# A change to a kernel

A Trainium2 kernel in Tile. Each change is traced through the code before it is run; then its result is given, and at the end why.

## The inputs

From the reference program:

~~~python
D_MODEL = 1024
BATCH = 1
SEQ = 4096
DEPTH = 1
CHUNK = 64
Q_BLOCK = 128
FOX_HEADS = 8
FOX_HEAD_DIM = 64
FOX_WIDTH = FOX_HEADS * FOX_HEAD_DIM
RET_HEADS = 4
RET_HEAD_DIM = 128
RET_WIDTH = RET_HEADS * RET_HEAD_DIM
D_MIX = FOX_WIDTH + RET_WIDTH
SPLIT_SIZES = [FOX_WIDTH, FOX_WIDTH, FOX_WIDTH, FOX_WIDTH, FOX_HEADS, RET_WIDTH, RET_WIDTH, RET_WIDTH, RET_WIDTH]
D_IN = sum(SPLIT_SIZES)
ROPE_BASE = 10000.0
NORM_EPS = 1e-6
GN_EPS = 1e-5
kernel_name = "hybrid_fox_retention_block"
_drawn_inputs = setup_inputs
def setup_inputs(seed: int = 0) -> dict:
    key = jax.random.key(seed)
    kx, kg1, kin, kfb, kout, kg2 = jax.random.split(key, 6)
    x = jax.random.normal(kx, (BATCH, SEQ, D_MODEL), jnp.float32)
    pre_norm_gain = 1.0 + 0.02 * jax.random.normal(kg1, (DEPTH, D_MODEL), jnp.float32)
    w_in = jax.random.normal(kin, (DEPTH, D_MODEL, D_IN), jnp.float32) * (D_MODEL ** -0.5)
    fox_forget_bias = jnp.linspace(1.0, 6.0, FOX_HEADS, dtype=jnp.float32)[None, :] + 0.01 * jax.random.normal(kfb, (DEPTH, FOX_HEADS), jnp.float32)
    w_out = jax.random.normal(kout, (DEPTH, D_MIX, D_MODEL), jnp.float32) * (D_MIX ** -0.5)
    post_norm_gain = 1.0 + 0.02 * jax.random.normal(kg2, (DEPTH, D_MODEL), jnp.float32)
    return {"x": x, "pre_norm_gain": pre_norm_gain, "w_in": w_in, "fox_forget_bias": fox_forget_bias, "w_out": w_out, "post_norm_gain": post_norm_gain}
def setup_inputs(seed=0):
    import zlib
    import numpy as np
    out = dict(_drawn_inputs(seed))
    spreads = {}
    factors = {}
    for name, (base, spread) in spreads.items():
        noise = np.random.default_rng([zlib.crc32(name.encode()), seed]).standard_normal(out[name].shape)
        drawn = base * np.exp(spread * noise) if base else spread * noise
        out[name] = __import__('jax').numpy.asarray(drawn.astype(out[name].dtype))
    for name, factor in factors.items():
        out[name] = (out[name] * factor).astype(out[name].dtype)
    return out
~~~

## The kernel

This version passes the check below.

~~~python
import math
from contextlib import ExitStack
import concourse.bass as bass
import concourse.tile as tile
from concourse import mybir
from concourse._compat import with_exitstack
F32 = mybir.dt.float32
F32R = mybir.dt.float32r
F16 = mybir.dt.float16
BF16 = mybir.dt.bfloat16
AF = mybir.ActivationFunctionType
ALU = mybir.AluOpType
AX = mybir.AxisListType
D = 1024
KT = 8
FH = 8
RH = 4
NEG = -1.0e30
NORM_EPS = 1e-6
GN_EPS = 1e-5
PSHIFT = 24.0
PASSES = ((0, 0), (0, 1), (1, 0))
COST_MM = 216.0
PLO_POOL = (1,)
@with_exitstack
def kernel_body(
    ctx: ExitStack,
    tc: tile.TileContext,
    x: bass.AP,
    pre_gain: bass.AP,
    w_in: bass.AP,
    fbias: bass.AP,
    w_out: bass.AP,
    post_gain: bass.AP,
    rope: bass.AP,
    cst: bass.AP,
    chunk_decay,
    out: bass.AP,
):
    nc = tc.nc
    S = x.shape[1]
    NT = S // 128
    NB = S // 512
    x2 = x[0]
    w2 = w_in[0]
    wo2 = w_out[0]
    out2 = out[0]
    KC = max(8, NB + 1)
    BUFS = dict(w=8, xt=8, kc=KC, vt=KC, s4=6, xq=4, lq=2, s2=8, z1=4, pf=2, ph=4, pl=4, sm=12, cc=2, st=4, pv=2, gen=2)
    sbp = ctx.enter_context(tc.tile_pool(name="sbp", bufs=1))
    psp = ctx.enter_context(tc.tile_pool(name="psp", bufs=1, space=bass.MemoryType.PSUM))
    drp = ctx.enter_context(tc.tile_pool(name="drp", bufs=1, space=bass.MemoryType.DRAM))
    cnt = [0]
    def SB(tag, shape, dt=F32):
        cnt[0] += 1
        return sbp.tile(shape, dt, tag=tag, name=f"{tag}_{cnt[0]}", bufs=BUFS.get(tag, 1))
    def PS(tag):
        cnt[0] += 1
        return psp.tile([128, 512], F32, tag=tag, name=f"{tag}_{cnt[0]}", bufs=BUFS[tag])
    def DR(name, shape, dt=F32):
        return drp.tile(shape, dt, tag=name, name=name)
    def f32(ap):
        return ap.bitcast(F32)
    def mm(o, lhsT, rhs, start, stop):
        nc.tensor.matmul(out=o, lhsT=lhsT, rhs=rhs, start=start, stop=stop, skip_group_check=True)
    def dma(o, i):
        nc.sync.dma_start(out=o, in_=i)
    chains = []
    def spawn(gen):
        if next(gen, None) is not None:
            chains.append(gen)
    def tick():
        for c in list(chains):
            if next(c, None) is None:
                chains.remove(c)
    done = set()
    def until(key):
        while key not in done:
            assert chains, key
            tick()
    def flush():
        while chains:
            tick()
    def tt(o, a, b, op):
        nc.vector.tensor_tensor(out=o, in0=a, in1=b, op=op)
    def ts(o, a, s1, s2, op0, op1):
        nc.vector.tensor_scalar(out=o, in0=a, scalar1=s1, scalar2=s2, op0=op0, op1=op1)
    def stt(o, a, s, b, op0, op1):
        nc.vector.scalar_tensor_tensor(out=o, in0=a, scalar=s, in1=b, op0=op0, op1=op1)
    XT = DR("XT", [NB, KT, 128, 2, 512])
    QL = [DR(f"QL{h}", [2, 64, S]) for h in range(FH)]
    KL = [DR(f"KL{h}", [2, 64, S]) for h in range(FH)]
    CK = DR("CK", [3, FH, S])
    ZO = DR("ZO", [3, 512])
    VD = [DR(f"VD{g}", [4, 128, NT, 129], F16) for g in range(2)]
    ZD = [DR(f"ZD{g}", [4, 128, NT, 64]) for g in range(2)]
    MX = [DR(f"MX{b}", [KT, 128, 4, 128]) for b in range(NB)]
    NC1 = 256 + RH * 128 + 2 * RH
    csb = SB("csb", [128, NC1])
    tri = csb[:, 0:128]
    idf = csb[:, 128:256]
    dpt = csb[:, 256 : 256 + RH * 128].rearrange("p (h i) -> p h i", h=RH)
    kdec = csb[:, 256 + RH * 128 : 256 + RH * 128 + RH]
    epsp = csb[:, 256 + RH * 128 + RH : NC1]
    idb = SB("idb", [128, 128], BF16)
    maskT = SB("maskT", [128, 128], BF16)
    maskM = SB("maskM", [128, 128], BF16)
    gain = SB("gain", [128, KT])
    fbb = SB("fbb", [128, FH])
    nhalf = SB("nhalf", [128, 4])
    vsc = [SB(f"vsc{g}", [128, 2]) for g in range(2)]
    state = [SB(f"state{h}", [128, 5, 128]) for h in range(2)]
    def setup():
        dma(gain, pre_gain[0].rearrange("(k p) -> p k", p=128))
        dma(csb, cst[:, 0:NC1])
    def setup2():
        dma(fbb, fbias[0:1, :].to_broadcast([128, FH]))
        nc.vector.memset(nhalf, -0.5)
        mk = SB("s2", [128, 2, 128])
        dma(mk, cst[:, NC1 : NC1 + 256].rearrange("p (a i) -> p a i", a=2))
        zo = SB("s2", [3, 512])
        nc.vector.memset(zo, 1.0)
        nc.vector.memset(zo[0:1], 0.0)
        dma(ZO, zo)
        on = SB("s2", [FH, 512])
        nc.vector.memset(on, 1.0)
        for b in range(NB):
            dma(CK[0, :, b * 512 : (b + 1) * 512], on)
        nc.vector.tensor_copy(out=idb, in_=idf)
        nc.vector.tensor_copy(out=maskT, in_=mk[:, 0, :])
        nc.vector.tensor_copy(out=maskM, in_=mk[:, 1, :])
    def w_raw(g, k):
        rows = slice(k * 128, (k + 1) * 128)
        raw = SB("s4", [128, 1024 + (FH if g == 0 else 0)])
        if g == 4:
            dma(raw, wo2[rows, :])
            return raw
        base = 0 if g < 2 else 2048 + FH
        src = w2[rows, base : base + 2048].rearrange("p (s c) -> p s c", s=4)[:, :, (g % 2) * 256 : (g % 2) * 256 + 256]
        if g == 0:
            dma(raw[:, 0:768].rearrange("p (s c) -> p s c", s=3), src[:, 0:3])
            dma(raw[:, 768:776], w2[rows, 2048 : 2048 + FH])
            dma(raw[:, 776:1032], src[:, 3])
        else:
            dma(raw.rearrange("p (s c) -> p s c", s=4), src)
        return raw
    def w_split(g, k, raw):
        wt = SB("w", [128, 2, 1024 + FH], F32R)
        n = raw.shape[1]
        hi, lo = wt[:, 0, 0:n], wt[:, 1, 0:n]
        if g == 4:
            nc.scalar.copy(out=hi, in_=raw)
            tt(lo, raw, f32(hi), ALU.subtract)
        else:
            gk = gain[:, k : k + 1]
            nc.scalar.activation(out=hi, in_=raw, func=AF.Copy, scale=gk)
            stt(lo, raw, gk, f32(hi), ALU.mult, ALU.subtract)
        return wt
    def v_scale(g, W):
        mk = SB("sm", [128, KT])
        for k in range(KT):
            nc.vector.tensor_reduce(out=mk[:, k : k + 1], in_=f32(W[k][:, 0, 512:768]), axis=AX.X, op=ALU.max, apply_absolute_value=True)
            if k + 1 < KT:
                yield 1
        m1 = SB("sm", [128, 1])
        nc.vector.tensor_reduce(out=m1, in_=mk, axis=AX.X, op=ALU.max)
        yield 1
        p = PS("gen")
        nc.tensor.transpose(p[0:1, 0:128], m1, idf)
        m2 = SB("sm", [1, 1])
        nc.vector.tensor_reduce(out=m2, in_=p[0:1, 0:128], axis=AX.X, op=ALU.max)
        yield 1
        ts(m2, m2, 1e-30, 1.0 / 32.0, ALU.max, ALU.mult)
        yield 1
        p2 = PS("gen")
        mm(p2[:, 0:1], tri[0:1, :], m2, True, True)
        yield 1
        nc.vector.tensor_copy(out=vsc[g][:, 1:2], in_=p2[:, 0:1])
        nc.vector.reciprocal(out=vsc[g][:, 0:1], in_=p2[:, 0:1])
        yield 1
        ts(vsc[g][:, 0:1], vsc[g][:, 0:1], 0.5, None, ALU.mult, ALU.bypass)
        done.add(("vsc", g))
    def a_load(b, n0, n1, tag="s4"):
        xs = []
        for t in range(n0, n1):
            xt_ = SB(tag, [128, D])
            dma(xt_, x2[b * 512 + t * 128 : b * 512 + (t + 1) * 128, :])
            xs.append(xt_)
        return xs
    def ptt(o, a, b, op):
        nc.gpsimd.tensor_tensor(out=o, in0=a, in1=b, op=op)
    def rstd_of(ss, n, scale, eps):
        v, r, a = (SB("sm", [128, 4])[:, 0:n] for _ in range(3))
        nc.gpsimd.tensor_scalar(out=v, in0=ss[:, 0:n], scalar1=scale, scalar2=eps, op0=ALU.mult, op1=ALU.add)
        ptt(r, v, nhalf[:, 0:n], ALU.pow)
        ptt(a, r, r, ALU.mult)
        ptt(a, a, v, ALU.mult)
        nc.gpsimd.tensor_scalar(out=a, in0=a, scalar1=-0.5, scalar2=1.5, op0=ALU.mult, op1=ALU.add)
        ptt(r, r, a, ALU.mult)
        return r
    def a_norm(xs, key):
        n = len(xs)
        ss = SB("sm", [128, 4])
        for t in range(n):
            junk = SB("s2", [128, D], BF16)
            nc.scalar.activation(out=junk, in_=xs[t], func=AF.Square, accum_out=ss[:, t : t + 1])
            yield 1
        r = rstd_of(ss, n, 1.0 / D, NORM_EPS)
        yield 1
        yield 1
        for t in range(n):
            ts(xs[t], xs[t], r[:, t : t + 1], None, ALU.mult, ALU.bypass)
            if t == n - 1:
                done.add(key)
            yield 1
    def split_bank(p, o):
        nc.scalar.copy(out=o[:, 0, :], in_=p)
        tt(o[:, 1, :], p, f32(o[:, 0, :]), ALU.subtract)
    def a_k(b, xs, t0, k, X):
        if t0 == 0:
            X.append(SB("kc" if b % 2 == 0 else "xt", [128, 2, 512], F32R))
        o = X[k]
        n = len(xs)
        until(("a", b, t0))
        p = PS("gen")
        for t in range(n):
            nc.tensor.transpose(p[:, t * 128 : (t + 1) * 128], xs[t][:, k * 128 : (k + 1) * 128], idf)
        sl = slice(t0 * 128, (t0 + n) * 128)
        nc.scalar.copy(out=o[:, 0, sl], in_=p[:, 0 : n * 128])
        yield 1
        tt(o[:, 1, sl], p[:, 0 : n * 128], f32(o[:, 0, sl]), ALU.subtract)
        if t0 + n == 4:
            done.add(("x", b, k))
            for _ in range(3):
                yield 1
            dma(XT[b, k], f32(o))
    def xt_load(b, k):
        o = SB("xt", [128, 2, 512], F32R)
        dma(f32(o), XT[b, k])
        return o
    def unit(outs, lhs, rhss):
        for k in range(KT):
            for i, (pw, px) in enumerate(PASSES):
                for o, r in zip(outs, rhss):
                    mm(o, lhs(k, pw, px), r(k, pw, px), k == 0 and i == 0, k == KT - 1 and i == 2)
            yield k
    def unit_T(W, X, col, p):
        return unit([p], lambda k, pw, px: W[k][:, pw, col : col + 128], [lambda k, pw, px: X[k][:, px, :]])
    def unit_N(W, X, t, cols, ps):
        return unit(
            ps,
            lambda k, pw, px: X[k][:, px, t * 128 : (t + 1) * 128],
            [lambda k, pw, px, c=c: W[k][:, pw, c[0] : c[1]] for c in cols],
        )
    def evac_qk(p, g, b, j):
        ih = 1 if j < 2 else 0
        if g == 0:
            hi, lo = SB("xq", [128, 512], F32R), SB("lq", [128, 512], F32R)
        else:
            st = SB("s4", [128, 2, 512], F32R)
            hi, lo = st[:, ih, :], st[:, 1 - ih, :]
        nc.scalar.copy(out=hi, in_=p)
        yield 1
        tt(lo, p, f32(hi), ALU.subtract)
        for _ in range(3):
            yield 1
        dst = QL if j < 2 else KL
        sl = slice(b * 512, (b + 1) * 512)
        for a in range(2):
            h = 4 * g + 2 * (j % 2) + a
            ps = slice(a * 64, (a + 1) * 64)
            if g == 0:
                dma(dst[h][ih, :, sl], f32(hi[ps]))
                dma(dst[h][1 - ih, :, sl], f32(lo[ps]))
            else:
                dma(dst[h][:, :, sl].rearrange("w p t -> p w t"), f32(st[ps]))
        stored.add((j, g, b))
    def fox_stage():
        vst = SB("s4", [128, 4, 4, 129], F16)
        nc.gpsimd.memset(vst[:, :, :, 64:65], 1.0)
        return vst, [None]
    def evac_vz(pv_, pz, g, b, t, vst, zst, pf_=None, ff=None):
        if t % 2 == 0:
            zst[0] = SB("s2", [128, 4, 2, 64])
        zs = zst[0]
        until(("vsc", g))
        f = vsc[g][:, 0:1]
        pvh = pv_.rearrange("p (h d) -> p h d", h=4)
        nc.scalar.activation(out=vst[:, :, t, 0:64], in_=pvh, func=AF.Copy, scale=f)
        th = SB("z1", [128, 256])
        nc.scalar.activation(out=th, in_=pz, func=AF.Tanh, scale=0.5)
        if pf_ is not None:
            tt(ff[:, t, :], pf_, fbb, ALU.add)
        yield 1
        stt(vst[:, :, t, 65:129], pvh, f, vst[:, :, t, 0:64], ALU.mult, ALU.subtract)
        stt(zs[:, :, t % 2, :], th.rearrange("p (h d) -> p h d", h=4), 1.0, pz.rearrange("p (h d) -> p h d", h=4), ALU.add, ALU.mult)
        for _ in range(3):
            yield 1
        if t % 2:
            dma(ZD[g][:, :, 4 * b + t - 1 : 4 * b + t + 1, :].rearrange("h p t d -> p h (t d)"), zs.rearrange("p h t d -> p h (t d)"))
        if t == 3:
            stored.add(("v", g, b))
            dma(VD[g][:, :, 4 * b : 4 * b + 4, :].rearrange("h p t d -> p h (t d)"), vst.rearrange("p h t d -> p h (t d)"))
    def forget_block(b, ff):
        n = 4 * FH
        f = ff.rearrange("p t h -> p (t h)")
        a = SB("sm", [128, n])
        e = SB("sm", [128, n])
        y = SB("sm", [128, n])
        q = SB("sm", [128, n])
        y2 = SB("sm", [128, n])
        yield 1
        yield 1
        stt(a, f, -1.0, f, ALU.mult, ALU.min)
        yield 1
        nc.scalar.activation(out=e, in_=a, func=AF.Exp)
        yield 1
        ts(y, e, 2.0, None, ALU.add, ALU.bypass)
        yield 1
        nc.vector.reciprocal(out=y, in_=y)
        yield 1
        tt(y, y, e, ALU.mult)
        yield 1
        tt(y2, y, y, ALU.mult)
        yield 1
        ts(q, y2, 1.0 / 17.0, None, ALU.mult, ALU.bypass)
        for c in (15.0, 13.0, 11.0, 9.0, 7.0, 5.0, 3.0):
            yield 1
            stt(q, q, 1.0 / c, y2, ALU.add, ALU.mult)
        yield 1
        stt(q, q, 1.0, y, ALU.add, ALU.mult)
        ts(a, f, 0.0, None, ALU.min, ALU.bypass)
        yield 1
        lf = SB("sm", [128, 4, FH])
        stt(lf.rearrange("p t h -> p (t h)"), q, -2.0, a, ALU.mult, ALU.add)
        yield 1
        yield 1
        p = PS("gen")
        for t in range(4):
            mm(p[0:FH, t * 128 : (t + 1) * 128], lf[:, t, :], tri, t == 0, t == 3)
        yield 1
        c = SB("s2", [FH, 512])
        carry = carries[-1]
        for t in range(4):
            sl = slice(t * 128, (t + 1) * 128)
            if t == 0 and carry is None:
                nc.vector.tensor_copy(out=c[:, sl], in_=p[0:FH, sl])
            else:
                prev = carry[:, 511:512] if t == 0 else c[:, t * 128 - 1 : t * 128]
                ts(c[:, sl], p[0:FH, sl], prev, None, ALU.add, ALU.bypass)
            yield 1
        carries.append(c)
        hi, lo = SB("s2", [FH, 512], F32R), SB("s2", [FH, 512], F32R)
        nc.scalar.activation(out=hi, in_=c, func=AF.Copy, scale=-8.0)
        yield 1
        stt(lo, c, -8.0, f32(hi), ALU.mult, ALU.subtract)
        for _ in range(3):
            yield 1
        dma(CK[1, :, b * 512 : (b + 1) * 512], f32(hi))
        dma(CK[2, :, b * 512 : (b + 1) * 512], f32(lo))
        stored.add(("c", b))
    carries = [None]
    stored = set()
    def phase_f0():
        setup()
        xs = a_load(0, 0, 4, "xt")
        raws = [w_raw(0, 0), w_raw(0, 1)]
        setup2()
        spawn(a_norm(xs, ("a", 0, 0)))
        flush()
        W = []
        X = []
        banks = [PS("st"), PS("st"), PS("st"), PS("st")]
        units = []
        vs = v_scale(0, W)
        for k in range(KT):
            W.append(w_split(0, k, raws[k]))
            if k + 2 < KT:
                raws.append(w_raw(0, k + 2))
            if k == KT - 2 and NB > 1:
                xa = a_load(1, 0, 2)
            spawn(a_k(0, xs, 0, k, X))
            tick()
            if k == 0:
                units = [unit_T(W, X, j * 128, banks[j]) for j in range(4)]
            until(("x", 0, k))
            for u in units:
                next(u)
            next(vs)
        chains.append(vs)
        for j in range(4):
            spawn(evac_qk(banks[j], 0, 0, j))
            tick()
        for b in range(NB):
            more = b + 1 < NB
            nX = []
            todo = []
            if more:
                if b:
                    xa = a_load(b + 1, 0, 2)
                xb = a_load(b + 1, 2, 4)
                todo = [(xa, 0, k) for k in range(KT)] + [(xb, 2, k) for k in range(KT)]
            ff = SB("sm", [128, 4, FH])
            ticks = [0 if b else 16]
            def f0_tick():
                ticks[0] += 1
                n = ticks[0]
                tick()
                if more:
                    if n == 9 or (b == 0 and n == 17):
                        spawn(a_norm(xa, ("a", b + 1, 0)))
                    if n == 18:
                        spawn(a_norm(xb, ("a", b + 1, 2)))
                    if n >= 28 and (n % 2 == 0 or b == 0) and todo:
                        xs, t0, k = todo.pop(0)
                        spawn(a_k(b + 1, xs, t0, k, nX))
            if b:
                for k in range(KT):
                    until(("x", b, k))
                for j in range(4):
                    p = PS("st")
                    for k in unit_T(W, X, j * 128, p):
                        f0_tick()
                    spawn(evac_qk(p, 0, b, j))
            vst, zst = fox_stage()
            if not more:
                flush()
                load_ready()
                for n in range(min(4, NB)):
                    load_x(n)
                for n in range(2):
                    load_lq(n)
            for t in range(4):
                pa = PS("st")
                pb = PS("pv")
                last = not more and t == 3
                for k in unit_N(W, X, t, ((512, 776), (776, 1032)), [pa[:, 0:264], pb[:, 0:256]]):
                    f0_tick()
                    if last:
                        f1.pre(k)
                spawn(evac_vz(pa[:, 0:256], pb[:, 0:256], 0, b, t, vst, zst, pa[:, 256:264], ff))
                if not more and t < 2:
                    for _ in max_tiles(t):
                        f0_tick()
            assert not todo
            spawn(forget_block(b, ff))
            X = nX
    class Group:
        def __init__(self, g):
            self.g = g
            self.W, self.X, self.raws = [], [], []
            self.done = 0
        def pre(self, k):
            self.raws.append(w_raw(self.g, k))
            if k >= 2:
                self.W.append(w_split(self.g, k - 2, self.raws[k - 2]))
            if self.g < 4:
                self.X.append(xt_load(0, k))
        def finish_pre(self):
            for k in (KT - 2, KT - 1):
                self.W.append(w_split(self.g, k, self.raws[k]))
    f1, r0, r1, og = Group(1), Group(2), Group(3), Group(4)
    nxt_group = {1: r0, 2: r1, 3: og}
    def group_blocks(G):
        X = G.X
        for b in range(NB):
            nX = []
            def hook(k, b=b, nX=nX):
                if b + 1 < NB:
                    nX.append(xt_load(b + 1, k))
                else:
                    nxt_group[G.g].pre(k)
            yield b, X, hook
            G.done = b + 1
            X = nX
    def fill_f1():
        G = f1
        G.finish_pre()
        W = G.W
        yield 20000.0
        for b, X, hook in group_blocks(G):
            for j in range(4):
                if b == 0 and j == 1:
                    spawn(v_scale(1, W))
                p = PS("gen")
                for k in unit_T(W, X, j * 128, p):
                    yield 3 * COST_MM
                spawn(evac_qk(p, 1, b, j))
            vst, zst = fox_stage()
            for t in range(4):
                p = PS("gen")
                for k in unit_N(W, X, t, ((512, 1024),), [p]):
                    if t == 3:
                        hook(k)
                    yield 3 * COST_MM
                spawn(evac_vz(p[:, 0:256], p[:, 256:512], 1, b, t, vst, zst))
    def rope_evac(p, rp, o, key):
        t2 = SB("s2", [128, 512])
        tt(o, p, rp[:, 0, :], ALU.mult)
        yield 1
        tt(t2[0:64], p[64:128], rp[0:64, 1, :], ALU.mult)
        yield 1
        tt(t2[64:128], p[0:64], rp[64:128, 1, :], ALU.mult)
        yield 1
        tt(o, o, t2, ALU.add)
        done.add(key)
    def group_norm(o, b, h, zz):
        o3 = o.rearrange("p (c i) -> p c i", c=4)
        mv = SB("sm", [128, 4, 2])
        bs = SB("sm", [128, 4, 6])
        yield 1
        for c in range(4):
            nc.vector.bn_stats(out=bs[:, c, :], in_=o3[:, c, :])
            if c % 2:
                yield 1
        for c in range(4):
            nc.vector.bn_aggr(out=mv[:, c, :], in_=bs[:, c, :])
        yield 1
        r = rstd_of(mv[:, :, 1], 4, 1.0, epsp[:, h : h + 1])
        for _ in range(3):
            yield 1
        for c in range(4):
            ts(o3[:, c, :], o3[:, c, :], mv[:, c, 0:1], r[:, c : c + 1], ALU.subtract, ALU.mult)
            if c % 2:
                yield 1
        stt(o3, o3, 0.5, zz, ALU.mult, ALU.mult)
        yield 1
        yield 1
        dma(MX[b][4 + h], o3)
    def retention(b, g, hh, qT, kT, vt, zt):
        h = 2 * (g - 2) + hh
        cd = chunk_decay[h]
        cs = [slice(c * 128, (c + 1) * 128) for c in range(4)]
        vh = slice(hh * 128, (hh + 1) * 128)
        until(("rope", g, b, hh))
        until(("rope", g, b, 2 + hh))
        pt = PS("gen")
        for c in range(4):
            nc.tensor.transpose(pt[:, cs[c]], kT[:, cs[c]], idf)
        yield 4 * 109
        kd = SB("s2", [128, 512])
        nc.scalar.activation(out=kd, in_=pt, func=AF.Copy, scale=kdec[:, h : h + 1])
        yield 0
        psc = PS("gen")
        for c in range(4):
            mm(psc[:, cs[c]], kT[:, cs[c]], qT[:, cs[c]], c == 0, c == 3)
        yield 4 * 218
        sT = SB("s2", [128, 512])
        tt(
            sT.rearrange("p (c i) -> p c i", c=4),
            psc.rearrange("p (c i) -> p c i", c=4),
            dpt[:, h : h + 1, :].to_broadcast([128, 4, 128]),
            ALU.mult,
        )
        yield 0
        pu = PS("gen")
        for c in range(4):
            mm(pu[:, cs[c]], kd[:, cs[c]], vt[:, c, vh], c == 0, c == 3)
        yield 4 * 218
        sa = state[hh]
        sl5 = [(4 * b + c) % 5 for c in range(5)]
        if b == 0:
            nc.vector.memset(sa[:, 0, :], 0.0)
        for c in range(4):
            stt(sa[:, sl5[c + 1], :], sa[:, sl5[c], :], cd, pu[:, cs[c]], ALU.mult, ALU.add)
        yield 0
        po = PS("gen")
        for c in range(4):
            mm(po[:, cs[c]], sT[:, cs[c]], vt[:, c, vh], c == 0, False)
            mm(po[:, cs[c]], qT[:, cs[c]], sa[:, sl5[c], :], False, c == 3)
        yield 8 * 218
        o = SB("s2", [128, 512])
        nc.scalar.copy(out=o, in_=po)
        spawn(group_norm(o, b, h, zt[:, :, vh]))
        yield 0
    def evac_r(p, t, vt, zt):
        nc.scalar.copy(out=vt[:, t, :], in_=p[:, 0:256])
        th = SB("z1", [128, 256])
        nc.scalar.activation(out=th, in_=p[:, 256:512], func=AF.Tanh, scale=0.5)
        yield 1
        stt(zt[:, t, :], th, 1.0, p[:, 256:512], ALU.add, ALU.mult)
    def fill_r(G):
        g = G.g
        G.finish_pre()
        W = G.W
        yield 10000.0
        rets = []
        fresh = [None]
        def pump(k):
            if k not in (3, 4, 6, 7) or (rets and rets[0] is fresh[0] and k < 6):
                return 0
            fresh[0] = None
            while rets:
                c = next(rets[0], None)
                if c is not None:
                    return c
                rets.pop(0)
            return 0
        for b, X, hook in group_blocks(G):
            vt = SB("s4", [128, 4, 256])
            zt = SB("s4", [128, 4, 256])
            for t in range(4):
                p = PS("gen")
                for k in unit_N(W, X, t, ((512, 1024),), [p]):
                    yield 3 * COST_MM + pump(k)
                spawn(evac_r(p, t, vt, zt))
                if t == 2:
                    rp = SB("s4", [128, 2, 512])
                    dma(rp, rope[b])
            for hh in range(2):
                qk = []
                for j in (hh, 2 + hh):
                    p = PS("gen")
                    for k in unit_T(W, X, j * 128, p):
                        if j == 3:
                            hook(k)
                        yield 3 * COST_MM + pump(k)
                    o = SB("s2", [128, 512])
                    spawn(rope_evac(p, rp, o, ("rope", g, b, j)))
                    qk.append(o)
                rets.append(retention(b, g, hh, qk[0], qk[1], vt, zt))
                fresh[0] = rets[-1]
        for _ in range(3):
            yield 1000.0
        while rets:
            yield 1000.0 + pump(6)
    items = [(h, qb) for h in range(FH) for qb in range(NB)]
    attn_done = {}
    chunks = {}
    chunk_list = [(h, c) for h in range(FH) for c in range(NB)]
    def is_stored(h, b):
        g = h // 4
        return all(x in stored for x in [("c", b), ("v", g, b)] + [(j, g, b) for j in range(4)])
    freed = [0]
    def load_ready():
        while cpos[0] < min(len(chunk_list), BUFS["kc"] + freed[0]) and is_stored(*chunk_list[cpos[0]]):
            load_chunk(*chunk_list[cpos[0]])
            cpos[0] += 1
    def get_chunk(h, c):
        while (h, c) not in chunks:
            if not is_stored(h, c):
                push(h)
            load_ready()
        return chunks[h, c]
    def load_chunk(h, c):
        kc = SB("kc", [128, 2, 512], F32R)
        sl = slice(c * 512, (c + 1) * 512)
        dma(f32(kc[:, 0, :]), KL[h].rearrange("w p t -> (w p) t")[:, sl])
        dma(f32(kc[0:3, 1, :]), CK[:, h, sl])
        dma(f32(kc[3:67, 1, :]), KL[h][0, :, sl])
        vt = SB("vt", [128, 4, 129], F16)
        dma(vt, VD[h // 4][h % 4, :, 4 * c : 4 * c + 4, :])
        chunks[h, c] = (kc, vt)
    xqs = {}
    lqs = {}
    def load_x(n):
        if n >= len(items):
            return
        h, qb = items[n]
        while not is_stored(h, qb):
            push(h)
        xq = SB("xq", [128, 512], F32R)
        sl = slice(qb * 512, (qb + 1) * 512)
        dma(f32(xq[0:3, :]), ZO)
        dma(f32(xq[3:67, :]), QL[h][1, :, sl])
        xqs[n] = xq
    def load_lq(n):
        if n >= len(items):
            return
        h, qb = items[n]
        lq = SB("lq", [128, 512], F32R)
        dma(f32(lq), QL[h].rearrange("w p t -> (w p) t")[:, qb * 512 : (qb + 1) * 512])
        z = SB("z1", [128, 4, 64])
        dma(z, ZD[h // 4][h % 4, :, 4 * qb : 4 * qb + 4, :])
        lqs[n] = (lq, z)
    def max_tiles(n):
        if n >= len(items):
            return
        h, qb = items[n]
        xq = xqs[n]
        mrow = SB("mrow", [128, 4, NB])
        for t in range(4):
            for c in range(qb + 1):
                kc, _ = get_chunk(h, c)
                diag = c == qb
                w = 128 * (t + 1) if diag else 512
                wm = max(w, 256)
                p = PS("st")
                mm(p[:, 0:wm], xq[0:67, t * 128 : (t + 1) * 128], kc[0:67, 1, 0:wm], True, not diag)
                if diag:
                    mm(p[:, w - 128 : w], idb, maskM, False, True)
                nc.vector.tensor_reduce(out=mrow[:, t, c : c + 1], in_=p[:, 0:w], axis=AX.X, op=ALU.max)
                yield 1
        spawn(max_row(n, xq, mrow, qb))
    def max_row(n, xq, mrow, qb):
        m4 = SB("sm", [128, 4])
        nc.vector.tensor_reduce(out=m4, in_=mrow[:, :, 0 : qb + 1], axis=AX.X, op=ALU.max, negate=True)
        for _ in range(5):
            yield 1
        p = PS("st")
        for t in range(4):
            nc.tensor.transpose(p[0:1, t * 128 : (t + 1) * 128], m4[:, t : t + 1], idf)
        yield 1
        ts(xq[0:1, :], p[0:1, :], PSHIFT, None, ALU.add, ALU.bypass)
        done.add(("m", n))
    def drain(gen):
        for _ in gen:
            pass
    cpos = [0]
    def attention():
        load_ready()
        for n in range(4):
            if n not in xqs:
                load_x(n)
        pvq = []
        LAG = 3
        def plo(kt):
            return nc.gpsimd.tensor_tensor if PLO_POOL[kt % len(PLO_POOL)] else nc.vector.tensor_tensor
        def emit_pv():
            it, kt, i, ph, pl, first, last = pvq.pop(0)
            h, qb = items[it["n"]]
            _, vt = chunks_use[it["n"], kt]
            if first:
                it["acc"] = [PS("pv"), PS("pv")]
            for t in range(max(0, i), 4):
                a = it["acc"][t // 2]
                o = (t % 2) * 256
                sl = slice(t * 128, (t + 1) * 128)
                v = vt[:, kt % 4, :]
                if first and t % 2 == 0:
                    mm(a[:, o : o + 129], ph[:, sl], v, True, False)
                    mm(a[:, o : o + 65], pl[:, sl], v[:, 0:65], False, i == t)
                else:
                    mm(a[:, o : o + 65], pl[:, sl], v[:, 0:65], False, False)
                    mm(a[:, o : o + 129], ph[:, sl], v, False, i == t)
            if qb == NB - 1 and kt % 4 == 3:
                freed[0] += 1
            load_ready()
            if i == 1 or last:
                b = 0 if i == 1 else 1
                if b == 0:
                    it["ac"] = SB("s2", [128, 4, 129])
                nc.scalar.copy(
                    out=it["ac"][:, 2 * b : 2 * b + 2, :],
                    in_=it["acc"][b].rearrange("p (t d) -> p t d", t=2)[:, :, 0:129],
                )
            if last:
                spawn(finish_item(it))
        def finish_item(it):
            h, qb = items[it["n"]]
            ac = it["ac"]
            z = it["z"]
            rec = SB("sm", [128, 4, 1])
            o = ac[:, :, 0:64]
            yield 1
            nc.vector.reciprocal(out=rec, in_=ac[:, :, 64:65])
            tt(o, o, ac[:, :, 65:129], ALU.add)
            yield 1
            ts(rec, rec, vsc[h // 4][:, 1:2], None, ALU.mult, ALU.bypass)
            tt(o, o, z, ALU.mult)
            yield 1
            tt(o, o, rec.to_broadcast([128, 4, 64]), ALU.mult)
            for _ in range(3):
                yield 1
            dma(MX[qb][h // 2][:, :, (h % 2) * 64 : (h % 2) * 64 + 64], o)
            attn_done[h, qb] = True
        chunks_use = {}
        for n, (h, qb) in enumerate(items):
            xq = xqs.pop(n)
            lq, z = lqs.pop(n)
            it = dict(n=n, z=z)
            until(("m", n))
            mg = max_tiles(n + 2)
            nm = 4 * (items[n + 2][1] + 1) + 1 if n + 2 < len(items) else 0
            steps = 4 * (qb + 1)
            em = 0
            for kt in range(steps):
                c, kk = kt // 4, kt % 4
                kc, vt = get_chunk(h, c)
                chunks_use[n, kt] = (kc, vt)
                i = kt - 4 * qb
                q0 = max(0, i) * 128
                qm = min(q0, 256)
                st = PS("st")
                mm(st[:, qm:512], kc[0:67, 1, kk * 128 : (kk + 1) * 128], xq[0:67, qm:512], True, False)
                mm(st[:, qm:512], kc[:, 0, kk * 128 : (kk + 1) * 128], lq[:, qm:512], False, i < 0)
                if i >= 0:
                    mm(st[:, q0 : q0 + 128], idb, maskT, False, True)
                pf = SB("pf", [128, 512])
                ph = SB("ph", [128, 512], F16)
                pl = SB("pl", [128, 512], F16)
                nc.scalar.activation(out=pf[:, q0:512], in_=st[:, q0:512], func=AF.Exp, scale=0.125)
                nc.scalar.activation(out=ph[:, q0:512], in_=st[:, q0:512], func=AF.Exp, scale=0.125)
                plo(kt)(out=pl[:, q0:512], in0=pf[:, q0:512], in1=ph[:, q0:512], op=ALU.subtract)
                pvq.append((it, kt, i, ph, pl, kt == 0, kt == steps - 1))
                tgt = (nm * (kt + 1)) // steps
                cost = 2 * (512 - qm) * 0.42 + (56 if i >= 0 else 0)
                while em < tgt:
                    em += 1
                    cost += 216 * (next(mg, None) or 0)
                if kt % 2 and len(pvq) > LAG:
                    for _ in range(2):
                        cost += 88 * (4 - max(0, pvq[0][2]))
                        emit_pv()
                yield cost
            drain(mg)
            load_x(n + 4)
            load_lq(n + 2)
        while pvq:
            emit_pv()
    def fill_o():
        G = og
        G.finish_pre()
        W = G.W
        gb = SB("s4", [128, D])
        dma(gb, post_gain[0:1, :].to_broadcast([128, D]))
        yield 10000.0
        banks = [0]
        def bank():
            banks[0] += 1
            return PS("gen" if attn_alive[0] else ("gen", "st", "st")[banks[0] % 3])
        def load_mx(n):
            mxt = SB("s4", [128, KT, 128])
            dma(mxt, MX[n // 4][:, :, n % 4, :].rearrange("e p d -> p e d"))
            mxs[n] = mxt
        def ready(n):
            return all((h, n // 4) in attn_done for h in range(FH))
        def fetch(n):
            while len(mxs) < 2 and mpos[0] < NT and mpos[0] <= n and ready(mpos[0]):
                load_mx(mpos[0])
                mpos[0] += 1
        mxs = {}
        mpos = [0]
        def prep(n):
            mxt = mxs.pop(n)
            X = []
            for half in range(2):
                p = bank()
                for e in range(4):
                    nc.tensor.transpose(p[:, e * 128 : (e + 1) * 128], mxt[:, half * 4 + e, :], idf)
                o = SB("xt", [128, 2, 512], F32R)
                split_bank(p, o)
                X += [o[:, :, e * 128 : (e + 1) * 128] for e in range(4)]
                yield 440
            Xs[n] = X
        def o_half(p, y, ss, hf, gb):
            junk = SB("s2", [128, 512], BF16)
            nc.scalar.activation(out=junk, in_=p, func=AF.Square, accum_out=ss[:, hf : hf + 1])
            tt(y[:, hf * 512 : (hf + 1) * 512], p, gb[:, hf * 512 : (hf + 1) * 512], ALU.mult)
            yield 1
        def o_final(y, ss, xr, r0_):
            yield 1
            ptt(ss[:, 2:3], ss[:, 0:1], ss[:, 1:2], ALU.add)
            r = rstd_of(ss[:, 2:3], 1, 1.0 / D, NORM_EPS)
            for _ in range(3):
                yield 1
            stt(y, y, r[:, 0:1], xr, ALU.mult, ALU.add)
            yield 1
            dma(out2[r0_ : r0_ + 128, :], y)
        Xs = {}
        for n in range(NT):
            if n not in Xs:
                while not ready(n):
                    yield -1
                flush()
                fetch(n)
                yield 4000.0
                yield from prep(n)
            r0_ = n * 128
            tag = "s4" if attn_alive[0] else "kc"
            xr = SB(tag, [128, D])
            dma(xr, x2[r0_ : r0_ + 128, :])
            y = SB(tag, [128, D])
            ss = SB("sm", [128, 4])
            X = Xs.pop(n)
            nxt = None
            for hf in range(2):
                p = bank()
                fetch(n + 2)
                if hf == 1 and n + 1 in mxs:
                    nxt = prep(n + 1)
                for k in unit(
                    [p],
                    lambda k, pw, px: X[k][:, px, :],
                    [lambda k, pw, px: W[k][:, pw, hf * 512 : (hf + 1) * 512]],
                ):
                    yield 3 * COST_MM
                    if nxt is not None and k in (1, 4):
                        yield next(nxt)
                spawn(o_half(p, y, ss, hf, gb))
            if nxt is not None:
                next(nxt, None)
            spawn(o_final(y, ss, xr, r0_))
        flush()
    attn_alive = [True]
    def fillers():
        yield from fill_f1()
        yield from fill_r(r0)
        yield from fill_r(r1)
        yield from fill_o()
    fg = fillers()
    alive = [True]
    def step_fill():
        try:
            tick()
            return next(fg)
        except StopIteration:
            alive[0] = False
            return -1
    def push(h):
        if h < 4 or not alive[0]:
            tick()
        else:
            step_fill()
    with tc.manual_schedule():
        phase_f0()
        RATIO = 1.18
        credit = 0.0
        for c in attention():
            tick()
            credit = min(credit + c * RATIO, 4000.0)
            while credit > 0 and alive[0]:
                u = step_fill()
                if u < 0:
                    break
                credit -= u
        attn_alive[0] = False
        flush()
        while alive[0]:
            if step_fill() < 0 and alive[0]:
                raise RuntimeError("the filler is blocked")
def _constants(S):
    import numpy as np
    half = 64
    f = np.float32
    inv = (f(1.0) / (f(10000.0) ** (np.arange(half, dtype=f) / f(half)))).astype(f)
    ang = (np.arange(S, dtype=f)[:, None] * inv[None, :]).astype(f)
    cos = np.cos(ang.astype(np.float64)).astype(f).T
    sin = np.sin(ang.astype(np.float64)).astype(f).T
    tab = np.stack([np.concatenate([cos, cos], 0), np.concatenate([-sin, sin], 0)], 0)
    rope = np.ascontiguousarray(tab.reshape(2, 128, S // 512, 512).transpose(2, 1, 0, 3))
    lg = np.log1p(-np.exp(np.linspace(math.log(1.0 / 32), math.log(1.0 / 512), RH)))
    dk = 128.0 ** -0.5
    i = np.arange(128)
    ii, jj = i[None, :], i[:, None]
    tri = (jj <= ii).astype(f)
    mT = np.where(jj > ii, f(NEG), f(0.0)).astype(f)
    parts = [tri, np.eye(128, dtype=f)]
    for h in range(RH):
        same = (ii // 64) == (jj // 64)
        earlier = (jj // 64) < (ii // 64)
        dist = np.where(same, np.abs(ii - jj), ii - jj)
        d = np.where(same | earlier, np.exp(lg[h] * dist), 0.0)
        parts.append((d * np.exp(-lg[h] * (ii + 1.0)) * dk).astype(f))
    parts.append(np.stack([np.exp(lg[h] * (127.0 - i)) * dk for h in range(RH)], 1).astype(f))
    parts.append(np.stack([GN_EPS * np.exp(-2.0 * lg[h] * (i + 1.0)) for h in range(RH)], 1).astype(f))
    parts += [mT, np.ascontiguousarray(mT.T)]
    cst = np.ascontiguousarray(np.concatenate(parts, 1))
    return rope, cst, [float(np.exp(lg[h] * 128.0)) for h in range(RH)]
_INS = ["x", "pre_norm_gain", "w_in", "fox_forget_bias", "w_out", "post_norm_gain"]
def kernel(**inputs):
    import numpy as _np
    import concourse.bacc as _bacc
    import concourse.tile as _tile
    from concourse import mybir as _mybir
    from concourse.bass_utils import run_bass_kernel_spmd as _run
    nc = _bacc.Bacc("TRN2", target_bir_lowering=False, num_devices=1, dynamic_dma_scratch_size=1024)
    arrays, args = {}, []
    shape = inputs["x"].shape
    rope, cst, decay = _constants(shape[1])
    named = [(n, inputs[n]) for n in _INS] + [("rope", rope), ("cst", cst)]
    for name, a in named:
        a = _np.ascontiguousarray(a)
        arrays[f"in_{name}_dram"] = a
        args.append(nc.dram_tensor(f"in_{name}_dram", a.shape, _mybir.dt.from_np(a.dtype), kind="ExternalInput").ap())
    out = nc.dram_tensor("out_0_dram", shape, _mybir.dt.from_np(_np.dtype("float32")), kind="ExternalOutput").ap()
    with _tile.TileContext(nc) as tc:
        kernel_body(tc, *args, decay, out)
    r = _run(nc, [arrays], core_ids=[0])
    return r.results[0]["out_0_dram"]
~~~

## The check

Each version is built for the chip and then run in the instruction-level simulator with its race detector on. The run must end, and the outputs must be finite and agree with the reference within bounds. A version can fail by a data race, a semaphore race, a deadlock, NaN or inf, wrong values, a read of memory that it has not written, or a refusal by the build. The simulator fills memory that was never written with NaN and refuses most reads of bytes that still belong to an earlier tile. Tile gives a tile its slot at its first write; tiles of one tag take their slots in the order in which the code first writes them, while other ready work may be reordered; a deadlock over slots is found when the kernel is built.

## Change 1, to the kernel above

~~~diff
--- before.py
+++ after.py
@@ -417,19 +417,18 @@
             if b:
                 for k in range(KT):
                     until(("x", b, k))
+                if not more and NB > 4:
+                    for n in range(4):
+                        load_x(n)
+                    load_ready()
+                    for n in range(2):
+                        load_lq(n)
                 for j in range(4):
                     p = PS("st")
                     for k in unit_T(W, X, j * 128, p):
                         f0_tick()
                     spawn(evac_qk(p, 0, b, j))
             vst, zst = fox_stage()
-            if not more:
-                flush()
-                load_ready()
-                for n in range(min(4, NB)):
-                    load_x(n)
-                for n in range(2):
-                    load_lq(n)
             for t in range(4):
                 pa = PS("st")
                 pb = PS("pv")
@@ -439,7 +438,7 @@
                     if last:
                         f1.pre(k)
                 spawn(evac_vz(pa[:, 0:256], pb[:, 0:256], 0, b, t, vst, zst, pa[:, 256:264], ff))
-                if not more and t < 2:
+                if not more and t < 2 and NB > 4:
                     for _ in max_tiles(t):
                         f0_tick()
             assert not todo
@@ -448,17 +447,30 @@
     class Group:
         def __init__(self, g):
             self.g = g
-            self.W, self.X, self.raws = [], [], []
-            self.done = 0
+            self.W, self.X = [], []
+            self.released = 0
         def pre(self, k):
-            self.raws.append(w_raw(self.g, k))
-            if k >= 2:
-                self.W.append(w_split(self.g, k - 2, self.raws[k - 2]))
+            if k == 0:
+                spawn(self.load())
+            self.released = k + 1
             if self.g < 4:
                 self.X.append(xt_load(0, k))
-        def finish_pre(self):
-            for k in (KT - 2, KT - 1):
-                self.W.append(w_split(self.g, k, self.raws[k]))
+        def load(self):
+            raws = [w_raw(self.g, k) for k in range(AHEAD)]
+            for _ in range(4):
+                yield 1
+            for k in range(KT):
+                while self.released <= k:
+                    yield 1
+                self.W.append(w_split(self.g, k, raws[k]))
+                if k + AHEAD < KT:
+                    raws.append(w_raw(self.g, k + AHEAD))
+                yield 1
+                yield 1
+        def wait(self):
+            while len(self.W) < KT:
+                yield 1500.0
+    AHEAD = 3
     f1, r0, r1, og = Group(1), Group(2), Group(3), Group(4)
     nxt_group = {1: r0, 2: r1, 3: og}
     def group_blocks(G):
@@ -471,13 +483,11 @@
                 else:
                     nxt_group[G.g].pre(k)
             yield b, X, hook
-            G.done = b + 1
             X = nX
     def fill_f1():
         G = f1
-        G.finish_pre()
+        yield from G.wait()
         W = G.W
-        yield 20000.0
         for b, X, hook in group_blocks(G):
             for j in range(4):
                 if b == 0 and j == 1:
@@ -581,9 +591,8 @@
         stt(zt[:, t, :], th, 1.0, p[:, 256:512], ALU.add, ALU.mult)
     def fill_r(G):
         g = G.g
-        G.finish_pre()
+        yield from G.wait()
         W = G.W
-        yield 10000.0
         rets = []
         fresh = [None]
         def pump(k):
@@ -712,6 +721,10 @@
         for n in range(4):
             if n not in xqs:
                 load_x(n)
+        if NB <= 4:
+            for n in range(2):
+                load_lq(n)
+                drain(max_tiles(n))
         pvq = []
         LAG = 3
         def plo(kt):
@@ -810,7 +823,7 @@
             emit_pv()
     def fill_o():
         G = og
-        G.finish_pre()
+        yield from G.wait()
         W = G.W
         gb = SB("s4", [128, D])
         dma(gb, post_gain[0:1, :].to_broadcast([128, D]))
~~~

### Trace

1. The diff, hunk by hunk.
   - `phase_f0`, last block: `load_x(0..3)` (tag `xq`), `load_ready()` (tags `kc`, `vt`) and `load_lq(0..1)` (tags `lq`, `z1`) move from after `fox_stage()` to before the four `unit_T` / `evac_qk` rounds. The `flush()` goes.
   - The `max_tiles` call gains `NB > 4`.
   - `Group`: `pre` now spawns a `load` generator (tags `s4`, `w`); `finish_pre` becomes `wait`; `AHEAD = 3`; `G.done` goes.
   - `fill_f1`, `fill_r` and `fill_o` use `yield from G.wait()`, and the fixed 20000 and 10000 yields go.
   - `attention` gains a branch for `NB <= 4`.

2. Constants. S = 4096, so NB = 8, NT = 32, KC = 9. `BUFS` gives `xq=4`, `lq=2`, `st=4`, `kc=9`, `s4=6`, `w=8`. `not more and NB > 4` holds at b = 7, and the `NB <= 4` branch in `attention` is dead.

3. Are the moved loads allowed to read their DRAM sources at b = 7? `load_x(n)` waits by `while not is_stored(h, qb): push(h)` for (0, n), n = 0..3. Those blocks' `stored.add` calls come many ticks before b = 7, as each later block ticks through 32 `unit_T` and 32 `unit_N` trips. `load_ready` is gated by `is_stored`, so chunk (0, 7) is not taken. The stores precede the loads in the code and Tile orders them as DRAM tiles. No stale read here.

4. Who else uses the tags of the moved loads? `evac_qk` has, for g == 0, `hi, lo = SB("xq", [128, 512], F32R), SB("lq", [128, 512], F32R)`. Thus `xq` and `lq` serve both as staging for Q/K stores and as the attention's query tiles. Before the change all 32 staging tiles (8 blocks × 4 j) were written before the first `load_x`; the order is now different.

5. The order of first writes on `xq` by hand. Blocks 0 to 6 make 28 staging tiles; each is released when its two `hi` DMAs finish, which needs nothing later. At b = 7 the new code writes xqs[0], xqs[1], xqs[2], xqs[3] by `dma(f32(xq[0:3, :]), ZO)`. That is four tiles for four slots. Then j = 0: `spawn(evac_qk(p, 0, 7, 0))` runs to the first yield at once, which allocates a fifth tile and emits `nc.scalar.copy(out=hi, in_=p)`. Its slot must come from the release of one of xqs[0..3].

6. When is xqs[0] released? A tile's release depends on all of its accessors. After its loads, those of xqs[0] are the `max_tiles(0)` matmuls (in the last block, after `evac_vz` of t = 0), the `ts(xq[0:1, :], ...)` in `max_row`, and the score matmul `mm(st[:, qm:512], kc[0:67, 1, ...], xq[0:67, qm:512], True, False)` in `attention()`, item 0. `attention()` begins after `phase_f0` returns. xqs[1], xqs[2] and xqs[3] have their score matmuls still later, so none of the four can be released inside the last block.

7. Can the machine get to those matmuls while the `hi` copy waits? Take the PSUM tag `st`, four banks. In block 7 the `unit_T` rounds take `p` for j = 0..3. The bank of j = 0 is read by `nc.scalar.copy(out=hi, in_=p)` and by `tt(lo, p, f32(hi), ALU.subtract)`. Next, `pa = PS("st")` for t = 0 takes a fifth bank and needs one of those four back. All four wait on their own `hi` copy, each in want of an `xq` slot. So the `unit_N` matmuls of t = 0 cannot start.

8. The cycle is then: the `unit_N` matmul into `pa` waits for an `st` bank; the bank waits for `evac_qk`'s copy; the copy waits for an `xq` slot; the slot waits for item 0's score matmul, which takes an `st` tile that the code writes after `pa`. Tiles of one tag are first written in code order, so the score's `st` tile cannot pass ahead of `pa`. Reordering of other ready work does not break this link.

9. Is there an independent exit, for instance a free bank outside these four? The four `st` slots are fully used by j = 0..3. ScalarE's queue is strict FIFO by the Trainium skill's TensorE page, so the Exp activations that attention needs also sit behind the blocked copy. That closes the cycle a second way.

10. The same test on `lq`: two slots, both taken by `load_lq(0)` and `load_lq(1)` before j = 0. `lo = SB("lq")` is first written by `tt(lo, ...)` and needs the release of lqs[0], whose last reader is `mm(st[:, qm:512], kc[:, 0, ...], lq[:, qm:512], False, i < 0)` in attention item 0. This is a second cycle of the same kind, needing only item 0.

11. Would the removed `flush()` have helped? It stood after the `evac_qk` spawns and emptied the chains; it freed nothing held by query tiles loaded earlier. Its absence is secondary: `get_chunk` and `load_x` still push until `is_stored`.

12. `kc` in the moved `load_ready`: block 6's `X` uses tag `kc` (8 tiles, 6 % 2 == 0) and block 7's uses `xt`. Block 6's readers are already emitted in `unit_N`, so chunk loads wait on earlier work only. This closes.

13. `Group.load`. `pre(0)` spawns it; `spawn` runs three `w_raw` calls on `s4`, then yields. `w_split(g, k)` waits for `self.released > k`, and `pre(k)` runs after the previous group's last matmuls on `W[k]` were emitted, so the eighth `w` slot order holds. About three raws live at once, as in the earlier two-behind pattern. `wait` yields 1500.0, and every `step_fill` ticks the chain first, so it advances. `AHEAD` is bound before `phase_f0()` runs. No fault found.

14. Ranking. The `xq` and `lq` cycles are certain for NB = 8 on every schedule, since they follow from slot counts and code order. No operand legality, space or uninitialised read problem is met earlier. The forecast is a deadlock over slots, expected to be found while the kernel is built, with block 7's `evac_qk` waiting for an `xq` slot held by the preloaded queries.

Verdict before the run: it deadlocks (chance of passing: 3 in 100).

### Result

The version deadlocked.

~~~text
DeadlockException: Deadlock detected!
Tile xq_627_4137 (needed by I-4139, InstTensorCopy from kernel.py::262) is waiting for a slot of tag 'xq' of pool 'sbp' (bufs=4); all of that tag's slots are held by xq_606_4045, xq_607_4048, xq_608_4051, xq_609_4054.
If the tiles on a line above must be live at the same time, raise bufs= for their tag or give some of them another tag.
  line 990, in kernel: with _tile.TileContext(nc) as tc:
~~~

## Why change 1 failed

Another version passed the same check. Against the failing version:

~~~diff
--- before.py
+++ after.py
@@ -255,7 +255,8 @@
     def evac_qk(p, g, b, j):
         ih = 1 if j < 2 else 0
         if g == 0:
-            hi, lo = SB("xq", [128, 512], F32R), SB("lq", [128, 512], F32R)
+            tags = ("xq", "lq") if b + 1 < NB else ("s2", "s2")
+            hi, lo = (SB(tag, [128, 512], F32R) for tag in tags)
         else:
             st = SB("s4", [128, 2, 512], F32R)
             hi, lo = st[:, ih, :], st[:, 1 - ih, :]
~~~

In the last block (b = 7) the moved `load_x(n)` calls for n = 0..3 write four `xq` tiles, filling the tag (`xq=4`). The message names them: xq_606, xq_607, xq_608 and xq_609, the consecutive numbers that four `load_x` calls give. `evac_qk` then takes `SB("xq", [128, 512], F32R)` for staging, and `nc.scalar.copy(out=hi, in_=p)` needs a fifth slot: xq_627, instruction I-4139, likely that of j = 0.

A holder is free only after its last reader, the score matmul on `xq[0:67, qm:512]` in `attention()`. That matmul needs an `st` tile first written after `pa`. The four `st` banks sit with j = 0..3, each waiting for its `hi` copy. The copy therefore waits for work that waits for the copy.

The deciding rule is that a slot is given at first write, in code order per tag, and is held until all accessors are done. The code gives the order and the message confirms the full tag.

In the kernel before the change the same staging lines were protected by position: the loads stood after the four `evac_qk` spawns and the `flush()`, so all 32 staging tiles came first.

The repair's `tags = ("xq", "lq") if b + 1 < NB else ("s2", "s2")` gives block 7's staging other slots. This cures the cycle, since the staging then needs no `xq` or `lq` slot held by the preloaded queries.

On a chip. The build stops while the instructions are being ordered, so no program exists and nothing reaches a chip.

The trace in hindsight. Step 5 decided it with four preloaded tiles in four slots and a fifth wanted, and steps 6 to 8 closed the cycle. No recounted number is wrong: 28 staging tiles in blocks 0 to 6, four `st` banks, two `lq` slots. Step 1 says too much in one place: the diff removes the fixed yields of `fill_f1` and `fill_r`, but `fill_o` keeps its `yield 10000.0`; the deadlock does not rest on it.

Step 9 took "sit behind the blocked copy" from ScalarE's queue, while the build stopped during ordering; there `tc.manual_schedule()` keeps ScalarE's instructions in the written order. Step 8 suffices without it.

The result settles that `xq` blocks first. The `lq` cycle of step 10 was not reported and so was not run by itself; the code supports it. The passing version lacks it, because `lo` also moves to `s2` in block 7. Step 13's finding of no fault in the `Group` changes agrees with the passing version, which keeps them.

To carry over. When loads that hold a tag's slots for a later phase are moved ahead of staging that uses the same tag, count the slots and check that each holder's last reader can run without that staging, including through shared PSUM tags.
